# A change to a kernel

A Trainium2 kernel in Tile. Each change is traced through the code before it is run; then its result is given, and at the end why.

## The inputs

From the reference program:

~~~python
D_MODEL = 1024
BATCH = 1
SEQ = 1024
DEPTH = 1
GRID_W = 64
CTX_LEN = 256
N_DIR = 2
RET_HEADS = 4
RET_DK = 128
RET_DV = 128
RET_WIDTH = RET_HEADS * RET_DV
RET_CHUNK = 128
RWKV_HEADS = 8
RWKV_N = 64
RWKV_WIDTH = RWKV_HEADS * RWKV_N
DECAY_LORA = 32
AAA_LORA = 32
GATE_LORA = 96
D_FF = 2816
N_MOD = 9
ROPE_BASE = 10000.0
NORM_EPS = 1e-6
RET_GN_EPS = 1e-5
RWKV_GN_EPS = 64e-5
IN_SPLITS = (RET_WIDTH, 2 * RET_WIDTH, 3 * RET_WIDTH, 4 * RET_WIDTH,
             4 * RET_WIDTH + RWKV_WIDTH, 4 * RET_WIDTH + 2 * RWKV_WIDTH, 4 * RET_WIDTH + 3 * RWKV_WIDTH,
             4 * RET_WIDTH + 3 * RWKV_WIDTH + D_MODEL)
IN_WIDTH = 4 * RET_WIDTH + 3 * RWKV_WIDTH + 2 * D_MODEL
kernel_name = 'hybrid_retention_rwkv7_macaron_dit'
_first_inputs = setup_inputs
_narrow_inputs = setup_inputs
~~~

The reference program's inputs, by name, type and shape:

~~~text
x: float32 [1, 1024, 1024]
c: float32 [1, 1024]
ctx: float32 [1, 256, 1024]
c_ctx: float32 [1024]
w_mod: float32 [1, 1024, 9216]
b_mod: float32 [1, 9216]
g_ffn1: float32 [1, 1024]
ffn1_w_gate: float32 [1, 1024, 2816]
ffn1_w_up: float32 [1, 1024, 2816]
ffn1_w_down: float32 [1, 2816, 1024]
g_mix: float32 [1, 1024]
w_in: float32 [1, 1024, 5632]
ret_decay_logit: float32 [1, 2, 4]
w_ret_o: float32 [1, 512, 1024]
rwkv_mu_rkv: float32 [1, 3, 512]
rwkv_mu_x: float32 [1, 3, 1024]
rwkv_w0: float32 [1, 2, 512]
rwkv_w1: float32 [1, 2, 1024, 32]
rwkv_w2: float32 [1, 2, 32, 512]
rwkv_a0: float32 [1, 2, 512]
rwkv_a1: float32 [1, 2, 1024, 32]
rwkv_a2: float32 [1, 2, 32, 512]
rwkv_g1: float32 [1, 1024, 96]
rwkv_g2: float32 [1, 96, 512]
rwkv_k_k: float32 [1, 512]
rwkv_k_a: float32 [1, 512]
rwkv_r_k: float32 [1, 8, 64]
rwkv_ln_w: float32 [1, 512]
rwkv_ln_b: float32 [1, 512]
w_rwkv_o: float32 [1, 512, 1024]
w_out: float32 [1, 1024, 1024]
g_ffn2: float32 [1, 1024]
ffn2_w_gate: float32 [1, 1024, 2816]
ffn2_w_up: float32 [1, 1024, 2816]
ffn2_w_down: float32 [1, 2816, 1024]
g_final: float32 [1024]
~~~

## The kernel

This version passes the check below. Parts that the changes do not touch are left out, as marked.

~~~python
import math
from contextlib import ExitStack
import numpy as np
import concourse.bass as bass
import concourse.tile as tile
from concourse import mybir
from concourse.masks import make_identity
from concourse._compat import with_exitstack
F32 = mybir.dt.float32
F32R = mybir.dt.float32r
AF = mybir.ActivationFunctionType
ALU = mybir.AluOpType
PSUM = bass.MemoryType.PSUM
P = 128
D = 1024
KT = 8
TL = 1024
TC = 256
T = TL + TC
# ... lines 20 to 23 left out
class Kern:
# ... lines 25 to 38 left out
    def wpools(self, ctx, nraw, nsplit, parts=1, **k):
        self.wraw = ctx.enter_context(self.tc.tile_pool(name="wraw", bufs=nraw, **k))
        self.wspl = ctx.enter_context(self.tc.tile_pool(name="wspl", bufs=nsplit, **k))
        self.parts = parts
    def unit(self, src, shape=1):
        nc = self.nc
        hi = self.wspl.tile([P, 1024], F32R, tag="whi", name="whi")
        lo = self.wspl.tile([P, 1024], F32R, tag="wlo", name="wlo")
        n, k = 1024 // self.parts, shape // self.parts
        for i in range(self.parts):
            raw = self.wraw.tile([P, n], F32, tag="wraw", name="wraw")
            if shape == 1:
                nc.sync.dma_start(out=raw, in_=src)
            else:
                nc.sync.dma_start(out=raw.rearrange("p (k c) -> p k c", k=k), in_=src[:, i * k:(i + 1) * k])
            s = slice(i * n, (i + 1) * n)
            nc.scalar.activation(hi[:, s], raw, AF.Copy)
            nc.gpsimd.tensor_tensor(out=lo[:, s], in0=raw, in1=hi[:, s].bitcast(F32), op=ALU.subtract)
        return hi, lo
    def cols(self, w, c0):
        return self.unit(w[:, c0:c0 + P].rearrange("(k p) c -> p k c", p=P), KT)
    def mm3(self, ps, w, ws, x, xs, start, stop, full=None):
        mm = self.nc.tensor.matmul
        xs = (full, xs) if full else xs
        mm(ps, w[0][:, ws], x[0][xs], start=start, stop=False)
        mm(ps, w[0][:, ws], x[1][xs], start=False, stop=False)
        mm(ps, w[1][:, ws], x[0][xs], start=False, stop=stop)
# ... lines 66 to 86 left out
        ps = pp.tile([P, 512], F32, tag="nps", name="nps")
# ... lines 88 to 93 left out
    def modulate(self, h, u, c0, n, rb, sc, sh, pool, nt=4):
        nc = self.nc
        for k in range(KT):
            t = pool.tile([P, 512], F32, tag="nt", name="nt", bufs=nt)[:, :n]
            nc.vector.scalar_tensor_tensor(out=t, in0=h[:, k, c0:c0 + n], scalar=sc[:, k:k + 1], in1=rb, op0=ALU.mult, op1=ALU.mult)
            hi, lo = u[0][:, k, :n], u[1][:, k, :n]
# ... lines 100 to 111 left out
        for nm, n in names:
# ... lines 113 to 117 left out
        ps = pp.tile([P, 512], F32, tag="tp", name="vps")
# ... lines 119 to 122 left out
        for nm, n in names:
# ... lines 124 to 127 left out
        ps = [pm.tile([P, 512], F32, tag="modr%d" % j, name="modr%d" % j) for j in range(2)]
# ... lines 129 to 166 left out
                st["ps"] = pp.tile([P, 512], F32, tag=tag, name="modps")
# ... lines 168 to 190 left out
    def ffn(self, ctx, u, h, groups, wg, wu, wd, gates, G, extra=(), done=None, cut=512, **where):
        nc, tc = self.nc, self.tc
        hp = ctx.enter_context(tc.tile_pool(name="hid", bufs=G + 1, **where))
# ... lines 194 to 198 left out
        def hidden(g_, u_, grp):
# ... lines 200 to 209 left out
            hl = hp.tile([P, n], F32R, tag="hl%d" % c0, name="hl")
            nc.vector.tensor_tensor(out=hl, in0=s, in1=hh.bitcast(F32), op=ALU.subtract)
            return hh, hl
        def down(fs, grp, o=0, w=None):
            c0, n, v = grp
            w = w or n
            for m in range(KT):
                ps = pd.tile([P, 512], F32, tag="psd", name="psd")[:, :w]
                for i, (wd_, hid) in enumerate(fs):
                    self.mm3(ps, wd_, slice(m * P, (m + 1) * P), hid, slice(o, o + w), i == 0, i == len(fs) - 1, full=slice(None))
                hs = h[:, m, c0 + o:c0 + o + w]
                nc.vector.scalar_tensor_tensor(out=hs, in0=ps, scalar=gates()[v][:, m:m + 1], in1=hs, op0=ALU.mult, op1=ALU.add)
        cols = lambda f: (self.cols(wg, f * P), self.cols(wu, f * P))
        rows = lambda f: self.unit(wd[f * P:(f + 1) * P, :])
        pend, ready = [], None
        for f in range(NF - G):
            g_, u_ = cols(f)
            hid = [hidden(g_, u_, grp) for grp in groups]
# ... lines 228 to 230 left out
            if ready:
                for gi, grp in enumerate(groups):
                    down([(d, x[gi]) for d, x in ready], grp)
                ready = None
            pend.append((d_, hid))
# ... lines 236 to 248 left out
        for gi, grp in enumerate(groups):
            hid = []
            for j, (g_, u_) in enumerate(gu):
                hid.append(hidden(g_, u_, grp))
                if ready and j == 0:
                    for i, x in enumerate(groups):
# ... lines 255 to 260 left out
            todo.append((grp, list(zip(ds, hid))))
        finish(*todo.pop())
    def start(self, ctx, h, u):
        nc, tc, a = self.nc, self.tc, self.a
        sp = ctx.enter_context(tc.tile_pool(name="s0", bufs=2, side="right"))
        sm = ctx.enter_context(tc.tile_pool(name="s0w", bufs=1))
        pp = ctx.enter_context(tc.tile_pool(name="s0p", bufs=2, space=PSUM, side="right"))
        pm = ctx.enter_context(tc.tile_pool(name="s0m", bufs=1, space=PSUM))
        self.columns([("c", 8), ("c_ctx", 8)], sp, pp, nc.scalar, "vecc")
        self.cs = self.keep.tile([P, KT, 2], F32, tag="cs", name="cs")
# ... lines 271 to 273 left out
        def tokens(c0, j):
            tb = c0 // P + j
            xt = sp.tile([P, D], F32, tag="xt", name="xt")
            src = a["x"][0, tb * P:(tb + 1) * P, :] if tb < 8 else a["ctx"][0, (tb - 8) * P:(tb - 7) * P, :]
# ... lines 278 to 280 left out
            for half in range(2):
# ... lines 282 to 288 left out
                else:
                    nc.scalar.activation(to, of, AF.Copy)
# ... lines 291 to 299 left out
        for c0, n, v in GROUPS:
# ... lines 301 to 306 left out
    def ffn1(self, ctx, h, u, done):
        nc, tc, a = self.nc, self.tc, self.a
        gates, now = [], []
        sx = ctx.enter_context(ExitStack())
        def pools(name, bufs):
            now[:] = [sx.enter_context(tc.tile_pool(name=name, bufs=bufs, side="right")), sx.enter_context(tc.tile_pool(name=name + "p", bufs=1, space=PSUM, side="right"))]
        def swap():
            sx.close()
            pools("n2", 1)
        pools("modp", 3)
        def gate1():
            for p in self.mod_dve(2, 2, *now, "mps"):
                p()
            for v in range(2):
                g = self.keep.tile([P, 8], F32, tag="g1_%d" % v, name="g1_%d" % v)
                nc.vector.tensor_scalar(out=g, in0=self.mods[2][v], scalar1=0.5, scalar2=None, op0=ALU.mult)
                gates.append(g)
        side = [gate1]
        for ch in range(3, 9):
            side += self.mod_dve(ch, 2 if ch < 5 else 1, *now, "mps")
        side.append(swap)
# ... lines 328 to 333 stand in the diff
class Mixer:
    def __init__(self, K, cst):
        self.K, self.nc, self.tc, self.a, self.cst = K, K.nc, K.tc, K.a, cst
        self.dram = {}
    def scratch(self, ctx):
        pool = ctx.enter_context(self.tc.tile_pool(name="dram", bufs=1, space=bass.MemoryType.DRAM))
        for nm, shape in (("h", [P, KT, TL]), ("r", [4, P, TL]), ("k", [4, P, T]), ("v", [4, P, T]), ("kk", [4, P, T]), ("wa", [P, T]),
                          ("g", [4, P, TL]), ("q", [4, P, TL]), ("rk", [4, P, T]), ("rv", [4, P, T]), ("sg", [4, P, TL]),
                          ("gret", [KT, P, TL]), ("grw", [KT, P, TL]), ("ro", [4, P, TL]), ):
            self.dram[nm] = pool.tile(shape, F32, tag=nm, name="d_" + nm)
        for i in range(2):
            self.dram["u", i] = pool.tile([P, KT, T], F32, tag="u%d" % i, name="d_u%d" % i)
        for p in range(8):
            for nm, shape in (("bv", [4, P, P]), ("y", [P, 512]), ("rw", [4, P, P])):
                self.dram[nm, p] = pool.tile(shape, F32, tag=nm + str(p), name="d_" + nm + str(p))
    def split(self, hi, lo, src, eng=None):
        nc = self.nc
        nc.scalar.activation(hi, src, AF.Copy)
        (eng or nc.vector).tensor_tensor(out=lo, in0=src, in1=hi.bitcast(F32), op=ALU.subtract)
    def zero_pads(self, pad):
        nc = self.nc
        nc.gpsimd.memset(pad[:, 0:1], 0.0)
        nc.gpsimd.memset(pad[:, TL + 1:TL + 3], 0.0)
        nc.gpsimd.memset(pad[:, PADW - 1:PADW], 0.0)
    def lora(self, u, pool, pp, pk):
        nc, K, a = self.nc, self.K, self.a
        late = []
        mx = K.vec["rwkv_mu_x"]
        for part in range(2):
            ncol = P if part == 0 else 96
            groups = ALL if part == 0 else LAT
            raw = pool.tile([P, KT, P], F32, tag="lraw", name="lraw", bufs=1)[:, :, :ncol]
            if part == 0:
                for z in range(2):
                    for i, nm in enumerate(("rwkv_w1", "rwkv_a1")):
                        c0 = i * 64 + z * 32
                        nc.sync.dma_start(out=raw[:, :, c0:c0 + 32], in_=a[nm][0, z].rearrange("(k p) c -> p k c", p=P))
# ... lines 371 to 373 left out
            wb = pool.tile([P, KT, P], F32, tag="lwb", name="lwb", bufs=1)[:, :, :ncol]
            for k in range(KT):
# ... lines 376 to 378 left out
            wa = pool.tile([P, KT, P], F32, tag="lwa", name="lwa", bufs=1)[:, :, :ncol]
            nc.vector.scalar_tensor_tensor(out=wa, in0=wb, scalar=-2.0, in1=raw, op0=ALU.mult, op1=ALU.add)
            sp = []
            for w, nm in ((wa, "a"), (wb, "b")):
                hi = K.wspl.tile([P, KT, P], F32R, tag="whi", name="lhi")[:, :, :ncol]
                lo = K.wspl.tile([P, KT, P], F32R, tag="wlo", name="llo")[:, :, :ncol]
                self.split(hi, lo, w, nc.gpsimd)
                sp.append((hi, lo))
            def pr(ps, w, c0, n):
                for k in range(KT):
                    us = (slice(None), k, slice(0, n))
                    nc.tensor.matmul(ps, w[0][:, k], u[c0][0][us], start=k == 0, stop=False)
                    nc.tensor.matmul(ps, w[0][:, k], u[c0][1][us], start=False, stop=False)
                    nc.tensor.matmul(ps, w[1][:, k], u[c0][0][us], start=False, stop=k == KT - 1)
            pad = pool.tile([P, PADW], F32, tag="pad", name="lpad")[:ncol]
            self.zero_pads(pad)
            for c0, n in groups:
                ps = pp.tile([P, 512], F32, tag="mm", name="lps")[:ncol, :n]
                pr(ps, sp[1], c0, n)
                nc.scalar.activation(pad[:, pcol(c0):pcol(c0) + n], ps, AF.Copy)
            if part:
                g2 = pool.tile([P, 512], F32, tag="lt", name="g2")[:96]
                nc.sync.dma_start(out=g2, in_=a["rwkv_g2"][0])
                g2h, g2l = (pool.tile([P, 512], F32R, tag="g2" + s, name="g2" + s, bufs=1)[:96] for s in "hl")
                self.split(g2h, g2l, g2)
            for c0, n in groups:
                ps = pp.tile([P, 512], F32, tag="mm", name="lps")[:ncol, :n]
# ... lines 406 to 408 left out
                nc.vector.tensor_tensor(out=t, in0=pad[:, q0 - 1:q0 - 1 + n], in1=pad[:, q0 + 1:q0 + 1 + n], op=ALU.add)
                nc.vector.tensor_tensor(out=t, in0=t, in1=ps, op=ALU.add)
                if part == 0:
                    nc.scalar.activation(t[:64], t[:64], AF.Tanh)
                    nc.sync.dma_start(out=self.dram["wa"][:, c0:c0 + n], in_=t)
                    continue
                nc.scalar.activation(t, t, AF.Sigmoid)
                th, tl = (pool.tile([P, 512], F32R, tag="lg" + s, name="lg" + s)[:96] for s in "hl")
                self.split(th, tl, t)
                def out(c0=c0, n=n, th=th, tl=tl):
                    for hp in range(4):
                        ps = pk.tile([P, 512], F32, tag="kk", name="gps")
                        hs = slice(hp * P, (hp + 1) * P)
                        for j, (x, y) in enumerate(((g2h, th), (g2h, tl), (g2l, th))):
                            nc.tensor.matmul(ps, x[:, hs], y, start=j == 0, stop=j == 2)
                        o = pool.tile([P, 512], F32, tag="lo", name="lo")
                        nc.scalar.activation(o, ps, AF.Copy)
                        nc.sync.dma_start(out=self.dram["g"][hp, :, c0:c0 + n], in_=o)
                late.append(out)
        return late
    def rkv(self, u, pool, pp, pk):
        nc, K, a = self.nc, self.K, self.a
        mu = K.vec["rwkv_mu_rkv"]
        om = K.keep.tile([P, 12], F32, tag="om", name="om")
        nc.vector.tensor_scalar(out=om, in0=mu, scalar1=-1.0, scalar2=1.0, op0=ALU.mult, op1=ALU.add)
# ... lines 434 to 436 left out
        def heads(j, nm):
            for hp in range(4):
                groups = LAT if j == 0 else ALL
# ... lines 440 to 442 left out
                for c0, n in groups:
                    ps = pp.tile([P, 512], F32, tag="mm", name="rps")[:, :n]
                    K.proj(ps, w, u[c0], n)
                    nc.scalar.activation(pad[:, pcol(c0):pcol(c0) + n], ps, AF.Copy)
                s = pool.tile([P, T], F32, tag="rs", name="rs", bufs=3)
                c = j * 4 + hp
                for t0, n in ((0, TL), (TL, TC))[:1 if j == 0 else 2]:
                    o = pcol(t0)
                    sv, pv = s[:, t0:t0 + n], pad[:, o:o + n]
                    nc.vector.tensor_tensor(out=sv, in0=pad[:, o - 1:o - 1 + n], in1=pad[:, o + 1:o + 1 + n], op=ALU.add)
                    nc.scalar.activation(pv, pv, AF.Copy, scale=om[:, c:c + 1])
                    nc.vector.scalar_tensor_tensor(out=sv, in0=sv, scalar=hm[:, c:c + 1], in1=pv, op0=ALU.mult, op1=ALU.add)
                    nc.sync.dma_start(out=self.dram[nm][hp, :, t0:t0 + n], in_=sv)
                if late:
                    late.pop(0)()
                if j == 1:
                    late.append(lambda hp=hp, s=s: self.unit_keys(hp, s, pool, pk))
# ... lines 460 to 465 left out
    def unit_keys(self, hp, k, pool, pp):
        nc, K = self.nc, self.K
        kc = K.vec["rwkv_k_k"][:, hp:hp + 1]
        for c0, n in ALL:
            ks = k[:, c0:c0 + n]
            sq, x, y = (pool.tile([P, 512], F32, tag="kk%d" % i, name="kk%d" % i, bufs=1)[:, :n] for i in range(3))
            nc.scalar.activation(sq, ks, AF.Square, scale=kc)
# ... lines 473 to 479 left out
            nc.vector.tensor_scalar(out=x, in0=x, scalar1=-0.5, scalar2=1.5, op0=ALU.mult, op1=ALU.add)
            nc.vector.tensor_tensor(out=y, in0=y, in1=x, op=ALU.mult)
            nc.vector.scalar_tensor_tensor(out=y, in0=ks, scalar=kc, in1=y, op0=ALU.mult, op1=ALU.mult)
            nc.sync.dma_start(out=self.dram["kk"][hp, :, c0:c0 + n], in_=y)
    def groups(self, which, u, here=False):
        for c0, n in which:
            for k in range(KT):
                for i in range(2):
                    if not here:
                        self.nc.sync.dma_start(out=u[i][:, k, :n].bitcast(F32), in_=self.dram["u", i][:, k, c0:c0 + n])
            yield c0, n, u
            here = False
    def block(self, u, n, col, pp):
        ps = pp.tile([P, 512], F32, tag="f", name="fps")[:, :n]
        self.K.proj(ps, self.K.cols(self.a["w_in"][0], col), u, n)
# ... lines 495 to 501 stand in the diff
                for k in ("cos", "sin"):
                    cs[k] = pool.tile([P, 512], F32, tag=k, name=k, bufs=1)
                    nc.sync.dma_start(out=cs[k], in_=a["cst_" + k][:, c0:c0 + n])
            for hd in range(4):
                for i, nm in enumerate(("q", "rk", "rv", "sg")):
                    if i in (0, 3) and not lat:
                        continue
                    ps = self.block(u, n, 512 * i + hd * P, pp)
                    t = pool.tile([P, 512], F32, tag="gs", name="gs")[:, :n]
                    if i == 3:
                        nc.scalar.activation(t, ps, AF.Tanh, scale=0.5)
                        nc.vector.scalar_tensor_tensor(out=t, in0=t, scalar=1.0, in1=ps, op0=ALU.add, op1=ALU.mult)
                    else:
                        nc.scalar.activation(t, ps, AF.Copy)
                    if i < 2 and lat:
                        sw = pool.tile([P, 512], F32, tag="rsw", name="rsw", bufs=1)
                        for b in range(0, P, 64):
                            nc.sync.dma_start(out=sw[b:b + 32], in_=t[b + 32:b + 64])
                            nc.sync.dma_start(out=sw[b + 32:b + 64], in_=t[b:b + 32])
                        nc.gpsimd.tensor_tensor(out=sw, in0=sw, in1=cs["sin"], op=ALU.mult)
                        nc.vector.tensor_tensor(out=t, in0=t, in1=cs["cos"], op=ALU.mult)
# ... lines 523 to 529 stand in the diff
                    g = pool.tile([P, 512], F32, tag="gs", name="gs")
                    self.nc.scalar.activation(g, ps, AF.Tanh, scale=0.5)
                    self.nc.sync.dma_start(out=self.dram[nm][m, :, c0:c0 + n], in_=g)
def host_consts():
    f = np.float32
    t = np.arange(TL)
    inv = (f(10000.0) ** (-np.arange(32, dtype=f) / f(32))).astype(f)
    cos, sin = np.empty((P, TL), f), np.empty((P, TL), f)
    for b, pos in ((0, t // 64), (64, t % 64)):
        ang = (pos.astype(f)[None, :] * inv[:, None]).astype(f)
        c, s = np.cos(ang).astype(f), np.sin(ang).astype(f)
        cos[b:b + 32] = cos[b + 32:b + 64] = c
# ... lines 542 to 551 left out
    for z in range(2):
        ta, tr = (t if z == 0 else 63 - t), t
        ja, jr = (j if z == 0 else 63 - j), j
        for e in range(2):
            A, R = slice(ab(e), ab(e) + 64), slice(64 - ab(e), 128 - ab(e))
# ... lines 557 to 565 left out
class Rwkv(Mixer):
    def consts_b(self, keep):
        nc, K, a, cst = self.nc, self.K, self.a, self.cst
# ... lines 569 to 574 left out
        nc.vector.tensor_scalar(out=self.ka2[:, 4:8], in0=v["rwkv_k_a"], scalar1=-1.0, scalar2=1.0, op0=ALU.mult, op1=ALU.add)
# ... lines 576 to 589 left out
    def prep(self, s, z, ring, tmp, pp):
        nc, K = self.nc, self.K
        TT = nc.vector.tensor_tensor
        p = PAIRS[z][s]
        lat, t0 = p < 8, p * P
        v4 = lambda x: x.rearrange("p h (c t) -> p h c t", t=C)
        wat = tmp.tile([P, P], F32, tag="wat", name="wat")
        nc.sync.dma_start(out=wat, in_=self.dram["wa"][:, t0:t0 + P])
        d = {}
        for nm in ("r", "k", "v", "kk")[0 if lat else 1:]:
            d[nm] = tmp.tile([P, 4, P], F32, tag="in_" + nm, name="in_" + nm)
            nc.sync.dma_start(out=d[nm], in_=self.dram[nm][:, :, t0:t0 + P].rearrange("h p t -> p h t"))
        w = tmp.tile([P, 8, 65], F32, tag="w", name="w", bufs=2)
        wi = tmp.tile([P, 8, 65], F32, tag="wi", name="wi", bufs=2)
        ta = tmp.tile([P, 4, P], F32, tag="ta", name="ta", bufs=2)
        m = tmp.tile([P, 4, P], F32, tag="m", name="m", bufs=2)
        pad, o = (0, 1) if z == 0 else (64, 0)
        for i in range(2):
            ps = pp.tile([P, 4, P], F32, tag="mm", name="l2ps")
            rs = slice(64 * i + 32 * z, 64 * i + 32 * z + 32)
            for hp in range(4):
                nc.tensor.matmul(ps[:, hp], self.w2[rs, hp * P:(hp + 1) * P], wat[rs], start=True, stop=True, tile_position=(rs.start, 0))
            for hp in range(4):
                b = self.hw0[:, 8 * i + 4 * z + hp:8 * i + 4 * z + hp + 1]
                nc.scalar.activation((ta if i else m)[:, hp], ps[:, hp], AF.Tanh, scale=0.5, bias=b)
        nc.scalar.activation(ta, ta, AF.Identity, scale=-0.5, bias=self.cc[:, 2:3])
# ... lines 616 to 618 left out
        for x, sgn in ((w, 0), (wi, 1)):
            nc.gpsimd.memset(x[:, :, pad:pad + 1], 0.0)
            nc.scalar.activation(x[:, :, o:o + C], th, AF.Exp, scale=(0.5 if sgn else -0.5) * CE, bias=self.cc[:, sgn:sgn + 1])
            x = rev(x.rearrange("p c t -> p (c t)"))
            nc.vector.tensor_tensor_scan(x, x, one, 0.0, op0=ALU.mult, op1=ALU.add)
# ... lines 624 to 626 left out
        bk = tmp.tile([P, 4, 4, C], F32, tag="bk", name="bk")
# ... lines 628 to 634 left out
        for hp in range(4):
            nc.scalar.activation(m[:, hp], ta[:, hp], AF.Identity, scale=self.ka2[:, hp:hp + 1], bias=self.ka2[:, 4 + hp:5 + hp])
# ... lines 637 to 644 left out
            pss = [pp.tile([P, 2, 2, P], F32, tag="mm", name="gps") for h in range(2)]
# ... lines 646 to 662 left out
            ps = pp.tile([P, 4, P], F32, tag="mm", name="bops")
# ... lines 664 to 670 left out
            ps = pp.tile([P, 2, 2, P], F32, tag="mm", name="btps")
# ... lines 672 to 676 left out
        ps = pp.tile([P, 4, P], F32, tag="mm", name="vtps")
# ... lines 678 to 707 left out
    def join(self, g, tmp, pq):
        nc, K = self.nc, self.K
        tt = tmp.tile([P, 8, 32], F32, tag="tt", name="tt")
        for e in range(2):
            of, os = ab(e), ab(e) + 32
            rf, rs = slice(of, of + 32), slice(os, os + 32)
# ... lines 714 to 721 left out
            for q in range(8):
                nc.tensor.matmul(psx[rf, q], tt[rs, q], gb(rs, q, rs), start=True, stop=True, tile_position=(os, of))
            nc.vector.tensor_copy(out=g[rf, e, :, :, rs].rearrange("p a b t -> p (a b) t"), in_=psx[rf])
    def chain(self, un, z, y, first, last, tmp, ps_):
        nc = self.nc
        p, ar, g, bt, wv, pc = (un[k] for k in ("p", "ar", "g", "bt", "wv", "pc"))
        mm = nc.tensor.matmul
        hc = [slice(64 * h, 64 * h + 64) for h in range(2)]
# ... lines 730 to 732 left out
        for e in (0, 1) if z == 0 else (1, 0):
            A, R = slice(ab(e), ab(e) + 64), slice(64 - ab(e), 128 - ab(e))
            q = ps_.tile([P, 4, P], F32, tag="q", name="q")
            qr, ac = (slice(0, P), slice(0, P)) if lat else (A, A)
            for hp in range(4):
                mm(q[qr, hp], ar[:, hp, e, ac], S[:, hp], start=hp == 0, stop=False)
            for hp, h in every:
                mm(q[A, hp, hc[h]], g[R, e, hp, h, A], wv[R, hp, e, hc[h]], start=False, stop=(hp, h) == (3, 1))
            qa = tmp.tile([P, 4, P], F32, tag="qa", name="qa")
            nc.scalar.activation(qa[A], q[A], AF.Copy)
            us = ps_.tile([P, 4, P], F32, tag="us", name="u")
            for hp, h in every:
                mm(us[A, hp, hc[h]], g[A, e, hp, h, A], qa[A, hp, hc[h]], start=True, stop=True)
            nc.scalar.activation(wv[A, :, e], us[A], AF.Copy)
            if not (last and e == 1 - z):
                st = us.rearrange("p h v -> p (h v)")[:, :256].rearrange("p (h v) -> p h v", h=4)
                for hp, h in every:
                    mm(st[hc[h], hp], bt[:, hp, e, hc[h]], wv[:, hp, e, hc[h]], start=True, stop=True)
                for h in range(2):
                    nc.gpsimd.tensor_tensor(out=S[hc[h], :, hc[h]], in0=S[hc[h], :, hc[h]], in1=pc[hc[h], e::2].unsqueeze(2).to_broadcast([64, 4, 64]), op=ALU.mult)
                for h in range(2):
                    nc.vector.tensor_tensor(out=S[hc[h], :, hc[h]], in0=S[hc[h], :, hc[h]], in1=st[hc[h]], op=ALU.add)
            if lat:
                for hp, h in every:
                    mm(q[R, hp, hc[h]], g[:, e, hp, h, R], wv[:, hp, e, hc[h]], start=False, stop=(hp, h) == (3, 1))
                if first:
                    nc.scalar.activation(y[R], f4(q[R]), AF.Copy)
                else:
                    nc.vector.tensor_tensor(out=y[R], in0=y[R], in1=f4(q[R]), op=ALU.add)
            yield
    def readout(self, p, y, tmp, pp):
        nc, K = self.nc, self.K
        t0 = p * P
        b3 = [P, 8, 64]
        y3 = y.rearrange("p (h v) -> p h v", v=64)
        mu = tmp.tile([P, 8], F32, tag="ymu", name="ymu")
        nc.vector.tensor_reduce(out=mu, in_=y3, axis=mybir.AxisListType.X, op=ALU.add)
        nc.vector.tensor_scalar(out=mu, in0=mu, scalar1=1.0 / 64, scalar2=None, op0=ALU.mult)
        nc.vector.tensor_tensor(out=y3, in0=y3, in1=mu.unsqueeze(2).to_broadcast(b3), op=ALU.subtract)
        sq = tmp.tile(b3, F32, tag="ysq", name="ysq", bufs=1)
        nc.scalar.activation(sq, y3, AF.Square)
        var = tmp.tile([P, 8], F32, tag="yvar", name="yvar")
        nc.vector.tensor_reduce(out=var, in_=sq, axis=mybir.AxisListType.X, op=ALU.add)
        nc.vector.tensor_scalar(out=var, in0=var, scalar1=1.0 / 64, scalar2=64e-5, op0=ALU.mult, op1=ALU.add)
        rs = K.rsqrt(tmp, var, 8, "yr")
        nc.vector.tensor_tensor(out=y3, in0=y3, in1=rs.unsqueeze(2).to_broadcast(b3), op=ALU.mult)
        ps = pp.tile([P, 4, P], F32, tag="us", name="ytps")
# ... lines 780 to 782 left out
        for hp in range(4):
            nc.vector.tensor_scalar(out=o[:, hp], in0=ps[:, hp], scalar1=K.vec["rwkv_ln_w"][:, hp:hp + 1], scalar2=K.vec["rwkv_ln_b"][:, hp:hp + 1], op0=ALU.mult, op1=ALU.add)
        x = y.rearrange("p (h t) -> p h t", h=4)
        for src, op in ((self.dram["bv", p], ALU.add), (self.dram["g"][:, :, t0:t0 + P], ALU.mult)):
            nc.sync.dma_start(out=x, in_=src.rearrange("h p t -> p h t"))
            nc.gpsimd.tensor_tensor(out=o, in0=o, in1=x, op=op)
        nc.sync.dma_start(out=self.dram["rw", p].rearrange("h p t -> p h t"), in_=o)
    def recurrences(self, ctx):
        nc, tc = self.nc, self.tc
        pool = lambda nm, bufs, **k: ctx.enter_context(tc.tile_pool(name=nm, bufs=bufs, **k))
        tmp, ring, ct = pool("btmp", 1), pool("bring", 4), pool("bct", 2)
        self.scr = pool("bscr", 2, space=bass.MemoryType.DRAM)
        pp, pc = (pool(nm, 2, space=PSUM) for nm in ("bpp", "bpc"))
        items = [(s, z) for s in range(10) for z in range(2)]
        un, seen = {}, set()
        def ready(i):
            s, z = items[i]
            un[i] = self.prep(s, z, ring, tmp, pp)
            self.inverse(un[i]["g"], nc.vector, tmp)
# ... lines 802 to 804 left out
        for s in range(10):
            old, ys, late, runs = late, [], [], []
            for z in range(2):
                u = un[2 * s + z]
                p, y = u["p"], None
                if p < 8:
                    y = ct.tile([P, 512], F32, tag="y", name="y", bufs=3)
                    if p in seen:
                        nc.sync.dma_start(out=y, in_=self.dram["y", p])
                    ys.append((p, y))
                runs.append(self.chain(u, z, y, p not in seen, s == 9, ct, pc))
                self.join(u["g"], tmp, pc)
                next(runs[z])
            for p, y in old:
                self.readout(p, y, ct, pc)
            for x in runs:
                next(x)
            for p, y in ys:
                if p in seen:
                    late.append((p, y))
                else:
                    nc.sync.dma_start(out=self.dram["y", p], in_=y)
                    seen.add(p)
            for i in (2 * s + 3, 2 * s + 4):
                if i < 20:
# ... lines 830 to 853 stand in the diff
        nc.scalar.dma_start(out=x, in_=a["ret_decay_logit"][0].rearrange("z h -> (z h)").unsqueeze(0).to_broadcast([P, 8]))
        t = [pool.tile([P, 8], F32, tag="gt%d" % i, name="gt%d" % i) for i in range(5)]
        nc.vector.scalar_tensor_tensor(out=t[0], in0=x, scalar=-1.0, in1=x, op0=ALU.mult, op1=ALU.min)
        nc.scalar.activation(t[0], t[0], AF.Exp)
        nc.vector.tensor_scalar(out=t[1], in0=t[0], scalar1=1.0, scalar2=None, op0=ALU.add)
        nc.scalar.activation(t[2], t[1], AF.Ln)
        nc.vector.tensor_scalar(out=t[1], in0=t[1], scalar1=-1.0, scalar2=None, op0=ALU.add)
        nc.vector.tensor_scalar(out=t[3], in0=t[1], scalar1=0.0, scalar2=None, op0=ALU.is_equal)
        nc.vector.tensor_tensor(out=t[2], in0=t[2], in1=t[3], op=ALU.add)
        nc.vector.tensor_tensor(out=t[1], in0=t[1], in1=t[3], op=ALU.add)
        nc.vector.reciprocal(out=t[4], in_=t[1])
        nc.vector.tensor_tensor(out=t[2], in0=t[2], in1=t[4], op=ALU.mult)
        nc.vector.tensor_tensor(out=t[2], in0=t[2], in1=t[0], op=ALU.mult)
        lg = keep.tile([P, 8], F32, tag="lg", name="lg")
        nc.vector.scalar_tensor_tensor(out=lg, in0=x, scalar=0.0, in1=t[2], op0=ALU.min, op1=ALU.subtract)
        self.dchunk = keep.tile([P, 8], F32, tag="dchunk", name="dchunk")
        nc.scalar.activation(self.dchunk, lg, AF.Exp, scale=128.0)
        ks = 128 ** -0.5
        cst = {}
        for k in ("idx", "dqe", "dif", "tri"):
            cst[k] = pool.tile(list(a["cst_" + k].shape), F32, tag="c_" + k, name="c_" + k)
            nc.scalar.dma_start(out=cst[k], in_=a["cst_" + k])
        self.dk = keep.tile([P, 8], F32, tag="dk", name="dk")
        for z in range(2):
            nc.scalar.activation(self.dk[:, 4 * z:4 * z + 4], lg[:, 4 * z:4 * z + 4], AF.Exp, scale=cst["idx"][:, z:z + 1])
        nc.vector.tensor_scalar(out=self.dk, in0=self.dk, scalar1=ks, scalar2=None, op0=ALU.mult)
        self.dq, self.gm = [], []
        for hd in range(4):
            row = []
            for z in range(2):
                d = keep.tile([P, P], F32, tag="dq%d_%d" % (z, hd), name="dq%d_%d" % (z, hd))
                nc.scalar.activation(d, cst["dqe"][:, z], AF.Exp, scale=lg[:, 4 * z + hd:4 * z + hd + 1])
                row.append(d)
            self.dq.append(row)
            m = keep.tile([P, P], F32, tag="gm%d" % hd, name="gm%d" % hd)
            m2 = pool.tile([P, P], F32, tag="gm2", name="gm2")
            for z, o in ((0, m), (1, m2)):
                nc.scalar.activation(o, cst["dif"][:, z], AF.Exp, scale=lg[:, 4 * z + hd:4 * z + hd + 1])
                nc.vector.scalar_tensor_tensor(out=o, in0=o, scalar=ks, in1=cst["tri"][:, z], op0=ALU.mult, op1=ALU.mult)
            nc.vector.tensor_tensor(out=m, in0=m, in1=m2, op=ALU.add)
            self.gm.append(m)
    def retention(self, hd, pool, pp):
        nc, K = self.nc, self.K
        four = lambda nm: pp.tile([P, 4, P], F32, tag="f", name=nm)
        q = pool.tile([P, TL], F32, tag="rq", name="rq")
        k = pool.tile([P, T], F32, tag="rk", name="rk")
        vt = pool.tile([P, 10, P], F32, tag="rkt", name="rvt", bufs=2)
        sg = pool.tile([P, TL], F32, tag="rsg", name="rsg")
        nc.sync.dma_start(out=vt, in_=self.dram["rv"][hd].rearrange("p (b t) -> p b t", t=P))
        for x, nm in ((k, "rk"), (q, "q"), (sg, "sg")):
            nc.sync.dma_start(out=x, in_=self.dram[nm][hd])
        blocks = [(b0, min(4, 10 - b0)) for b0 in range(0, 10, 4)]
        vh = pool.tile([P, 10, P], F32, tag="rv", name="rv")
        for b0, nb in blocks:
# ... lines 908 to 910 left out
            nc.scalar.activation(vh[:, b0:b0 + nb], ps[:, :nb], AF.Copy)
        kt = [pool.tile([P, 10, P], F32, tag="rkt", name="rkt", bufs=2) for z in range(2)]
        for b0, nb in blocks:
# ... lines 914 to 916 left out
            for z in range(2):
                nc.scalar.activation(kt[z][:, b0:b0 + nb], ps[:, :nb], AF.Copy, scale=self.dk[:, 4 * z + hd:4 * z + hd + 1])
        st = [pool.tile([P, 8, P], F32, tag="rst%d" % z, name="rst%d" % z) for z in range(2)]
        for z, seq in enumerate(([8, 9] + list(range(7)), [9, 8] + list(range(7, 0, -1)))):
            cur = None
            for s0 in range(0, 9, 4):
                ps = four("stps")
                for j, c in enumerate(seq[s0:s0 + 4]):
                    nc.tensor.matmul(ps[:, j], kt[z][:, c], vh[:, c], start=True, stop=True)
                for j in range(min(4, 9 - s0)):
                    s = s0 + j
# ... lines 928 to 930 left out
                    else:
                        dst = st[z][:, (s - 1) if z == 0 else (8 - s)]
                        nc.vector.scalar_tensor_tensor(out=dst, in0=cur, scalar=self.dchunk[:, 4 * z + hd:4 * z + hd + 1], in1=ps[:, j], op0=ALU.mult, op1=ALU.add)
# ... lines 934 to 936 left out
        for c0 in (0, 4):
# ... lines 938 to 942 left out
            nc.vector.tensor_tensor(out=pm, in0=ps, in1=self.gm[hd].unsqueeze(1).to_broadcast([P, 4, P]), op=ALU.mult)
            qd = [pool.tile([P, 4, P], F32, tag="rqd%d" % z, name="rqd") for z in range(2)]
            for z, eng in ((0, nc.vector), (1, nc.gpsimd)):
                eng.tensor_tensor(out=qd[z], in0=q4, in1=self.dq[hd][z].unsqueeze(1).to_broadcast([P, 4, P]), op=ALU.mult)
# ... lines 947 to 951 left out
            nc.scalar.activation(yt[:, c0:c0 + 4], py, AF.Copy)
# ... lines 953 to 956 left out
        ve = pool.tile([P, 8], F32, tag="rve", name="rve")
        nc.vector.tensor_scalar(out=ve, in0=mv[:, :, 1], scalar1=1e-5, scalar2=None, op0=ALU.add)
        rs = K.rsqrt(pool, ve, 8, "rr")
        nc.vector.tensor_scalar(out=rs, in0=rs, scalar1=0.5, scalar2=None, op0=ALU.mult)
        for c0 in (0, 4):
            ps = four("ytps")
            for j in range(4):
                c = c0 + j
                nc.vector.tensor_scalar(out=yt[:, c], in0=yt[:, c], scalar1=mv[:, c, 0:1], scalar2=rs[:, c:c + 1], op0=ALU.subtract, op1=ALU.mult)
                nc.tensor.transpose(ps[:, j], yt[:, c], K.ident)
            cs = slice(c0 * P, (c0 + 4) * P)
# ... lines 968 to 1006 stand in the diff
            ws = [(m, K.cols(self.a["w_out"][0], m * P)) for m in ms]
            for c0, n in LAT:
                for m, w in ws:
                    hs = h[:, m, c0:c0 + n]
                    nc.sync.dma_start(out=hs, in_=self.dram["h"][:, m, c0:c0 + n])
                    ps = pp.tile([P, 512], F32, tag="mm", name="ops")
                    K.proj(ps, w, u[c0], n)
                    nc.vector.scalar_tensor_tensor(out=hs, in0=ps, scalar=K.mods[5][0][:, m:m + 1], in1=hs, op0=ALU.mult, op1=ALU.add)
                if ms[-1] == KT - 1:
                    done(c0, n)
    def final(self, h, out, c0, n, pool, pn, pp, gf):
        nc, K = self.nc, self.K
        nb = n // P
        r = K.inv_rms(K.sum_squares(h, c0, n, pool, pn), nb, pool)
        for b in range(nb):
            o = pool.tile([P, 2, 512], F32, tag="o", name="o", bufs=2)
            t0 = c0 + b * P
            for half in range(2):
                ps = pp.tile([P, 512], F32, tag="gu", name="fps")
                for j in range(4):
                    nc.tensor.transpose(ps[:, j * P:(j + 1) * P], h[:, half * 4 + j, t0:t0 + P], K.ident)
                nc.vector.scalar_tensor_tensor(out=o[:, half], in0=ps, scalar=r[:, b:b + 1], in1=gf[:, half * 512:half * 512 + 512], op0=ALU.mult, op1=ALU.mult)
            nc.sync.dma_start(out=out[0, t0:t0 + P, :], in_=o.rearrange("p a b -> p (a b)"))
@with_exitstack
def tile_kernel(ctx, tc, a, out):
    nc = tc.nc
    K = Kern(tc, a)
    K.mods, K.vec = {}, {}
    M = Rest(K, {})
    M.scratch(ctx)
    K.keep = ctx.enter_context(tc.tile_pool(name="keep", bufs=1))
    K.ident = K.keep.tile([P, P], F32, tag="ident", name="ident")
    make_identity(nc, K.ident)
    K.ones = K.keep.tile([P, 2], F32, tag="ones", name="ones")
    nc.vector.memset(K.ones, 1.0)
    def consts(names, pool):
        for k in names:
            t = pool.tile(list(a["cst_" + k].shape), F32, tag="c_" + k, name="c_" + k)
            nc.scalar.dma_start(out=t, in_=a["cst_" + k])
            M.cst[k] = t
    right = lambda ctx, nm: ctx.enter_context(tc.tile_pool(name=nm, bufs=1, side="right"))
    left = lambda ctx, nm, bufs=1: ctx.enter_context(tc.tile_pool(name=nm, bufs=bufs))
    banks = lambda ctx, nm, bufs, **k: ctx.enter_context(tc.tile_pool(name=nm, bufs=bufs, space=PSUM, **k))
    hl = lambda pool, c0, n, t="": (pool.tile([P, KT, n], F32R, tag="uh" + t, name="uh"), pool.tile([P, KT, n], F32R, tag="ul" + t, name="ul"))
    s0, s1, s2 = ExitStack(), ExitStack(), ExitStack()
    u0 = right(s0, "u0")
    u = {0: hl(u0, 0, 512)}
    p1 = right(s1, "u1")
    for c0, n, v in GROUPS[1:]:
        u[c0] = hl(p1, c0, n, str(c0))
    h = right(s2, "h").tile([P, KT, T], F32, tag="h", name="h")
    K.wpools(s1, 2, 4)
    with ExitStack() as s:
        K.start(s, h, u)
    def mixer_in(pool, pp, c0, n):
        v = 0 if c0 < TL else 1
        if v == 0:
            nc.sync.dma_start(out=M.dram["h"][:, :, c0:c0 + n], in_=h[:, :, c0:c0 + n])
# ... lines 1065 to 1068 left out
        for i in range(2):
            nc.sync.dma_start(out=M.dram["u", i][:, :, c0:c0 + n], in_=u[c0][i].bitcast(F32))
    with ExitStack() as s:
        K.ffn1(s, h, u, mixer_in)
    s2.close()
    with ExitStack() as s:
        pp, pk = banks(s, "app", 6), banks(s, "apk", 2)
        kp, sp = left(s, "ak"), left(s, "a1", 2)
        consts(("blk",), kp)
        M.rkv(u, sp, pp, pk)
    s1.close()
    with ExitStack() as s:
        pf = banks(s, "bpf", 2, side="right")
        with ExitStack() as s1:
            kp = left(s1, "bk")
# ... lines 1084 to 1100 stand in the diff
    w2, (K.wraw, K.wspl) = (K.wraw, K.wspl), w1
    n3, n3p = left(s3, "n3"), banks(s3, "n3p", 2, side="right")
    sc = K.scale_of(K.vec["g_ffn2"], K.mods[7][0], "sc3")
    g2 = K.keep.tile([P, 8], F32, tag="g2", name="g2")
    nc.vector.tensor_scalar(out=g2, in0=K.mods[8][0], scalar1=0.5, scalar2=None, op0=ALU.mult)
    M.residual(u, h, pp, lambda c0, n: K.modulate(h, u[c0], c0, n, K.norm_rows(h, c0, n, n3, n3p), sc, K.mods[6][0], n3, 3))
    K.wraw, K.wspl = w2
    sw.close()
    s1.close()
    s3.close()
    with ExitStack() as s:
        fp, pn = left(s, "ftmp"), banks(s, "fpp", 1)
        gf = fp.tile([P, D], F32, tag="gf", name="gf")
        nc.scalar.dma_start(out=gf, in_=a["g_final"].unsqueeze(0).to_broadcast([P, D]))
        K.ffn(s, u, h, GROUPS[:2], a["ffn2_w_gate"][0], a["ffn2_w_up"][0], a["ffn2_w_down"][0], lambda: [g2], 2,
              done=lambda c0, n: M.final(h, out, c0, n, fp, pn, K.pg, gf), cut=256, side="right")
    s2.close()
    rs.close()
_INS = ["x", "c", "ctx", "c_ctx", "w_mod", "b_mod", "g_ffn1", "ffn1_w_gate", "ffn1_w_up", "ffn1_w_down", "g_mix", "w_in",
        "ret_decay_logit", "w_ret_o", "rwkv_mu_rkv", "rwkv_mu_x", "rwkv_w0", "rwkv_w1", "rwkv_w2", "rwkv_a0", "rwkv_a1",
        "rwkv_a2", "rwkv_g1", "rwkv_g2", "rwkv_k_k", "rwkv_k_a", "rwkv_r_k", "rwkv_ln_w", "rwkv_ln_b", "w_rwkv_o", "w_out",
        "g_ffn2", "ffn2_w_gate", "ffn2_w_up", "ffn2_w_down", "g_final"]
def kernel(**inputs):
# ... lines 1124 to 1137 left out
    out = nc.dram_tensor("out_0_dram", (1, TL, D), F32, kind="ExternalOutput").ap()
# ... lines 1139 to 1142 left out
~~~

## The check

Each version is built for the chip and then run in the instruction-level simulator with its race detector on. The run must end, and the outputs must be finite and agree with the reference within bounds. A version can fail by a data race, a semaphore race, a deadlock, NaN or inf, wrong values, a read of memory that it has not written, or a refusal by the build. The simulator fills memory that was never written with NaN and refuses most reads of bytes that still belong to an earlier tile. Tile gives a tile its slot at its first write; tiles of one tag take their slots in the order in which the code first writes them, while other ready work may be reordered; a deadlock over slots is found when the kernel is built. The race detector takes semaphore waits and drains, with what follows from them, as order. Queue order serves between TensorE's matmuls and transposes, except in the row-tile case below; on another engine it does not order a compute instruction's write after an earlier compute instruction's read, whatever the distance. It also counts as data races, when nothing orders them, two engines on one PSUM bank and 32-partition quadrant, reads included; two matmuls from different row tiles of one tiling mode into one bank and quadrant; and two Pool instructions in which different Q7 cores both read or both write the same 16 partitions, the cores being counted from each operand's start partition. A wait on an engine's compute instruction covers its earlier compute instructions. Most reads of SBUF or PSUM bytes last written under another tensor's name are refused, padding included.

## Change 1, to the kernel above

~~~diff
--- before.py
+++ after.py
@@ -328,6 +328,7 @@
         self.ffn(ctx, u, h, GROUPS, a["ffn1_w_gate"][0], a["ffn1_w_up"][0], a["ffn1_w_down"][0], lambda: gates, 1, side, lambda c0, n: done(*now, c0, n))
 LAT = ((0, 512), (512, 512))
 ALL = ((0, 512), (512, 512), (1024, 256))
+TURN = (ALL[0], ALL[2], ALL[1])
 PADW = 1284
 def pcol(c0):
     return c0 + 1 if c0 < TL else c0 + 3
@@ -495,7 +496,7 @@
         return ps
     def qkvg(self, u, pool, pp):
         nc, a = self.nc, self.a
-        for c0, n, u in self.groups(ALL, u, True):
+        for c0, n, u in self.groups(TURN, u, True):
             lat = c0 < TL
             if lat:
                 cs = {}
@@ -523,7 +524,7 @@
                         nc.vector.tensor_tensor(out=t, in0=t, in1=sw, op=ALU.add)
                     nc.sync.dma_start(out=self.dram[nm][hd, :, c0:c0 + n], in_=t)
     def gates(self, u, pool, pp):
-        for c0, n, u in self.groups(LAT, u):
+        for c0, n, u in self.groups(LAT[::-1], u, True):
             for m0, nm in ((3584, "gret"), (4608, "grw")):
                 for m in range(8):
                     ps = self.block(u, n, m0 + m * P, pp)
@@ -830,24 +831,19 @@
                     ready(i)
         for p, y in late:
             self.readout(p, y, ct, pc)
-    def fill(self, su, u, pf):
+    def fill(self, u, pf):
         rpool = lambda ctx, nm, bufs: ctx.enter_context(self.tc.tile_pool(name=nm, bufs=bufs, side="right"))
-        with ExitStack() as s1:
-            self.K.wpools(s1, 2, 2, 2, side="right")
-            self.qkvg(u, rpool(s1, "qkvg", 2), pf)
-        su.close()
-        with ExitStack() as s1:
-            rk = rpool(s1, "rkeep", 1)
-            with ExitStack() as s2:
-                self.gammas(rk, rpool(s2, "gtmp", 1))
-            rt = rpool(s1, "rtmp", 1)
-            for hd in range(4):
-                self.retention(hd, rt, pf)
-        with ExitStack() as s1:
-            up = rpool(s1, "u", 1)
-            u = [up.tile([P, KT, 512], F32R, tag="u" + s, name="u" + s) for s in "hl"]
-            self.K.wpools(s1, 2, 2, 2, side="right")
-            self.gates(u, rpool(s1, "gates", 2), pf)
+        for f in (self.qkvg, self.gates):
+            with ExitStack() as s1:
+                self.K.wpools(s1, 2, 2, 2, side="right")
+                f(u, rpool(s1, f.__name__, 2), pf)
+    def retentions(self, ctx, pp):
+        rpool = lambda nm, bufs: ctx.enter_context(self.tc.tile_pool(name=nm, bufs=bufs, side="right"))
+        rk = rpool("rkeep", 1)
+        self.gammas(rk, rk)
+        rt = rpool("rtmp", 1)
+        for hd in range(4):
+            self.retention(hd, rt, pp)
     def gammas(self, keep, pool):
         nc, a = self.nc, self.a
         x = keep.tile([P, 8], F32, tag="gx", name="gx")
@@ -968,39 +964,44 @@
             nc.vector.tensor_tensor(out=sg[:, cs], in0=sg[:, cs], in1=ps.rearrange("p c t -> p (c t)"), op=ALU.mult)
             nc.sync.dma_start(out=self.dram["ro"][hd, :, cs], in_=sg[:, cs])
 class Rest(Rwkv):
-    def merge(self, u, ctx):
-        nc, tc, K, a = self.nc, self.tc, self.K, self.a
-        big, pool, pp = ctx
-        hl = lambda nm: (big.tile([P, 4, TL], F32R, tag=nm + "h", name=nm + "h"), big.tile([P, 4, TL], F32R, tag=nm + "l", name=nm + "l"))
-        ro, rw = hl("ro"), hl("rw")
-        for x, nm in ((ro, "ro"), (rw, "rw")):
-            for c0, n in LAT:
-                for k in range(4):
-                    t = pool.tile([P, 512], F32, tag="t0", name="t0")
-                    if nm == "ro":
-                        nc.sync.dma_start(out=t, in_=self.dram[nm][k, :, c0:c0 + n])
-                    else:
-                        for j in range(4):
-                            nc.sync.dma_start(out=t[:, j * P:(j + 1) * P], in_=self.dram[nm, c0 // P + j][k])
-                    self.split(x[0][:, k, c0:c0 + n], x[1][:, k, c0:c0 + n], t)
+    def heads_in(self, nm, big, pool):
+        x = big.tile([P, 4, TL], F32R, tag="h", name=nm + "h"), big.tile([P, 4, TL], F32R, tag="l", name=nm + "l")
+        for c0, n in LAT:
+            for k in range(4):
+                t = pool.tile([P, 512], F32, tag="t0", name="t0")
+                if nm == "ro":
+                    self.nc.sync.dma_start(out=t, in_=self.dram[nm][k, :, c0:c0 + n])
+                else:
+                    for j in range(4):
+                        self.nc.sync.dma_start(out=t[:, j * P:(j + 1) * P], in_=self.dram[nm, c0 // P + j][k])
+                self.split(x[0][:, k, c0:c0 + n], x[1][:, k, c0:c0 + n], t)
+        return x
+    def heads_out(self, x, wo, gate, pool, pp, out):
+        nc, K = self.nc, self.K
         for m in range(KT):
             if m % 2 == 0:
-                ws = [K.unit(a[nm][0][:, m * P:(m + 2) * P].rearrange("(k p) c -> p k c", p=P), 4) for nm in ("w_ret_o", "w_rwkv_o")]
+                w = K.unit(self.a[wo][0][:, m * P:(m + 2) * P].rearrange("(k p) c -> p k c", p=P), 4)
             for c0, n in LAT:
-                ts = []
-                for nm, w, x in (("gret", ws[0], ro), ("grw", ws[1], rw)):
-                    gt = pool.tile([P, 512], F32, tag=nm, name=nm)
-                    nc.sync.dma_start(out=gt, in_=self.dram[nm][m, :, c0:c0 + n])
-                    ps = pp.tile([P, 512], F32, tag="mm", name="rwps")
-                    for k in range(4):
-                        o = k * 256 + m % 2 * P
-                        K.mm3(ps, w, slice(o, o + P), x, (slice(None), k, slice(c0, c0 + n)), k == 0, k == 3)
-                    nc.vector.scalar_tensor_tensor(out=gt, in0=gt, scalar=1.0, in1=ps, op0=ALU.add, op1=ALU.mult)
-                    ts.append(gt)
-                nc.vector.tensor_tensor(out=ts[0], in0=ts[0], in1=ts[1], op=ALU.add)
-                hi, lo = (x[:, m] for x in u[c0])
-                nc.scalar.activation(hi, ts[0], AF.Copy, scale=0.5)
-                nc.vector.scalar_tensor_tensor(out=lo, in0=ts[0], scalar=0.5, in1=hi.bitcast(F32), op0=ALU.mult, op1=ALU.subtract)
+                gt = pool.tile([P, 512], F32, tag="gt", name=gate)
+                nc.sync.dma_start(out=gt, in_=self.dram[gate][m, :, c0:c0 + n])
+                ps = pp.tile([P, 512], F32, tag="mm", name="rwps")
+                for k in range(4):
+                    o = k * 256 + m % 2 * P
+                    K.mm3(ps, w, slice(o, o + P), x, (slice(None), k, slice(c0, c0 + n)), k == 0, k == 3)
+                out(m, c0, n, gt, ps)
+    def merge_rwkv(self, h, big, pool, pp):
+        def out(m, c0, n, gt, ps):
+            self.nc.vector.scalar_tensor_tensor(out=h[:, m, c0:c0 + n], in0=gt, scalar=1.0, in1=ps, op0=ALU.add, op1=ALU.mult)
+        self.heads_out(self.heads_in("rw", big, pool), "w_rwkv_o", "grw", pool, pp, out)
+    def merge_ret(self, h, u, big, pool, pp):
+        nc = self.nc
+        def out(m, c0, n, gt, ps):
+            nc.vector.scalar_tensor_tensor(out=gt, in0=gt, scalar=1.0, in1=ps, op0=ALU.add, op1=ALU.mult)
+            nc.vector.tensor_tensor(out=gt, in0=gt, in1=h[:, m, c0:c0 + n], op=ALU.add)
+            hi, lo = (x[:, m] for x in u[c0])
+            nc.scalar.activation(hi, gt, AF.Copy, scale=0.5)
+            nc.vector.scalar_tensor_tensor(out=lo, in0=gt, scalar=0.5, in1=hi.bitcast(F32), op0=ALU.mult, op1=ALU.subtract)
+        self.heads_out(self.heads_in("ro", big, pool), "w_ret_o", "gret", pool, pp, out)
     def residual(self, u, h, pp, done):
         nc, K = self.nc, self.K
         for ms in ((0, 1), (2, 3, 4), (5, 6, 7)):
@@ -1084,17 +1085,21 @@
             consts(("blk", "msk"), kp)
             M.consts_b(kp)
             M.recurrences(s1)
-        M.fill(s0, u[0], pf)
-        s1, s2 = ExitStack(), ExitStack()
-        pp = banks(s1, "cpp", 6)
-        m_in = left(s2, "cbig"), left(s2, "ctmp", 2), pp
-        rs, sw = ExitStack(), ExitStack()
-        h = right(rs, "h").tile([P, KT, TL], F32, tag="h", name="h")
-        pool = right(rs, "u")
-        u = {c0: hl(pool, c0, n, str(c0)) for c0, n in LAT}
-        K.wpools(sw, 2, 3, side="right")
-        M.merge(u, m_in)
-        s2.close()
+        M.fill(u[0], pf)
+        s0.close()
+    s1, s2, sw, rs = ExitStack(), ExitStack(), ExitStack(), ExitStack()
+    pp = banks(s1, "cpp", 4)
+    h = right(rs, "h").tile([P, KT, TL], F32, tag="h", name="h")
+    tmp, rw = left(s2, "ctmp", 3), left(s2, "crw")
+    with ExitStack() as s:
+        M.retentions(s, banks(s, "rp", 4))
+        K.wpools(s, 2, 3, side="right")
+        M.merge_rwkv(h, rw, tmp, pp)
+    pool = right(rs, "u")
+    u = {c0: hl(pool, c0, n, str(c0)) for c0, n in LAT}
+    K.wpools(sw, 2, 3, side="right")
+    M.merge_ret(h, u, left(s2, "cro"), tmp, pp)
+    s2.close()
     w1 = K.wraw, K.wspl
     s2, s3 = ExitStack(), ExitStack()
     K.wpools(s2, 2, 6)
~~~

### Trace

1. The diff, hunk by hunk.
 - `TURN = (ALL[0], ALL[2], ALL[1])` gives the order (0,512), (1024,256), (512,512).
 - `qkvg` walks `TURN` with `here=True`. `gates` walks `LAT[::-1]` with `here=True` on the same `u`.
 - `fill` no longer takes `su`. It loops over `qkvg` and `gates`, each with fresh `wpools(2, 2, 2)` and a pool named by `f.__name__`.
 - `retentions` is new. It opens `rkeep`, calls `self.gammas(rk, rk)`, opens `rtmp` and runs four heads with PSUM pool `pp`. The pool `gtmp` is gone.
 - `merge` is split into `heads_in`, `heads_out`, `merge_rwkv` and `merge_ret`. Tags are `h`, `l`, `t0`, `gt`, PSUM `mm`. The rwkv half goes through `h`.
 - The driver closes `s0` itself, leaves the `bpf` scope earlier, and opens `cpp` with 4 banks and `rp` with 4.

2. Does each group see its own columns in `u`? In `qkvg`, trip 1 is (0,512) with `here` True, so there is no load; `u[0]` holds columns 0..511. Then `here = False`. Trip 2 loads 1024..1279 into `u[i][:, k, :256]`, and trip 3 loads 512..1023 in full. `gates` starts at (512,512) with no load, which is exactly what trip 3 left. Its second trip loads 0..511 from `self.dram["u", i]`, written in `mixer_in`. This closes on `for c0, n, u in self.groups(LAT[::-1], u, True):`.

3. Does the context trip in the middle use rotary tiles? `cs` is set under `if lat:`, and its printed use stands under `if i < 2 and lat`. On trip 2, `i in (0, 3) and not lat` skips q and sg, and the rotation is not entered. On trip 3 `cs = {}` is rebuilt, with `cos` and `sin` at `bufs=1` released by trip 1. No stale use.

4. Pool nesting. `fill` opens and closes its right-side pools above `u0`, then `s0.close()` removes `u0`. `rs` opens `h` on the right. `retentions` and `wpools(s, ...)` stack above it and close with `s`. Only then come `u` in `rs` and the pools of `sw`. The order is last in, first out.

5. PSUM banks. `cpp` uses tag `mm` with 4 bufs and `rp` uses tag `f` (from `four`) with 4 bufs: 8 banks of 8. The tags of left-out retention lines are not visible. After `s` closes, 4 remain, and `n3p` adds 2.

6. SBUF at the widest merge, in bytes per partition.
 - `h`: 8·1024·4 = 32768.
 - `u`: two groups × two parts × 8·512·4 = 65536.
 - `wraw`: 2·4096 = 8192; `wspl`: 2 tags·3·4096 = 24576.
 - `ctmp`: tags `t0` and `gt`, 3·2048 each = 12288.
 - `crw`: 32768; `cro`: 32768.
 - The sum is 208896, plus `keep`.

 The removed `merge` had `cbig` 65536, `ctmp` 3 tags·2·2048 = 12288, and the same `h`, `u` and weight pools: 208896 as well. `keep` gains no printed tile, so this peak is equal to that of a version that built.

7. Now `gammas(rk, rk)`. Parameters `keep` and `pool` become one pool with `bufs=1`. Do any tags from the two families coincide?
 - `keep` tags: `gx`, `lg`, `dchunk`, `dk`, `dq%d_%d`, and `tag="gm%d" % hd`, that is `gm0`, `gm1`, `gm2`, `gm3`.
 - `pool` tags: `gt0`..`gt4`, `c_idx`, `c_dqe`, `c_dif`, `c_tri`, and `tag="gm2"` for `m2`.

 The name `gm2` is in both lists. In the kernel above these were different pools (`rkeep` and `gtmp`), so the equal names did not meet. Now they share a single slot.

8. The head loop by hand, with the slot of `gm2`.
 - hd=0: `m` takes `gm0`. `m2` takes the only `gm2` slot at its first write, the z=1 activation. `nc.vector.tensor_tensor(out=m, in0=m, in1=m2, op=ALU.add)` is its last access, so the slot is released.
 - hd=1: `m` takes `gm1`. `m2` takes `gm2` again and is released after its add.
 - hd=2: `m = keep.tile([P, P], F32, tag="gm%d" % hd, ...)` is now also tag `gm2`. In `for z, o in ((0, m), (1, m2))`, z=0 writes `m` first, so `m` owns the slot. z=1 runs `nc.scalar.activation(o, cst["dif"][:, z], AF.Exp, ...)` into `m2`, a different tile of tag `gm2`, and must wait until `m` is released.

9. Can `m` be released before that write? The release follows all accessors of `m`. These include the add, which reads `in1=m2`, and `self.gm[hd].unsqueeze(1)` in `retention` for head 2. The add needs `m2` written; `m2` needs the slot; the slot needs the add done. That is a cycle.

 Could reordering help, with `m2` written first? Tiles of one tag are first written in code order, and z=0 precedes z=1. Even with `m2` first, the add needs both tiles alive while one slot exists. No schedule escapes.

10. Remaining places, briefly. `merge_rwkv` writes every `h[:, m, c0:c0 + n]` for m=0..7 and both `LAT` groups before `merge_ret` reads the same slices, so no unwritten read. `heads_in` in `crw` and `cro` uses tags `h` and `l` in separate pools. The `scalar_tensor_tensor` calls read at most one PSUM operand (`ps`) on VectorE, within the limit the Trainium skill's PSUM page sets. `residual` overwrites `h` by DMA after `merge_ret` read it, a dependency on the same tile that Tile tracks. `f.__name__` exists on a bound method.

11. Weighing. The column order, pool nesting, banks and SBUF peak close. The one fault is the merged tag `gm2` with one slot and two tiles that a single instruction needs together, at hd=2. It is certain on every schedule and is met while the kernel is built, before any value is simulated. The forecast is a slot deadlock reported by the build.

Verdict before the run: it deadlocks (chance of passing: 3 in 100).

### Result

The version deadlocked.

~~~text
DeadlockException: Deadlock detected!
Tile gm2_20008 (needed by I-20011, InstActivation from kernel.py::887) is waiting for a slot of tag 'gm2' (without tag= or offset=, a tile's tag is its name) of pool 'rkeep' (bufs=1); all of that tag's slots are held by gm2_20007.
Tile rq_20634 (needed by I-20640, InstDMACopy from kernel.py::900) is waiting for a slot of tag 'rq' (without tag= or offset=, a tile's tag is its name) of pool 'rtmp' (bufs=1); all of that tag's slots are held by rq_20432.
Tile rqd_20570 (needed by I-20572, InstTensorTensor from kernel.py::942) is waiting for a slot of tag 'rqd0' of pool 'rtmp' (bufs=1); all of that tag's slots are held by rqd_20533.
Tile rqd_20571 (needed by I-20573, InstTensorTensor from kernel.py::942) is waiting for a slot of tag 'rqd1' of pool 'rtmp' (bufs=1); all of that tag's slots are held by rqd_20534.
Tile gret_21298 (needed by I-21299, InstDMACopy from kernel.py::986) is waiting for a slot of tag 'gt' of pool 'ctmp' (bufs=3); all of that tag's slots are held by gret_21241, gret_21260, gret_21279.
Tile rsg_20637 (needed by I-20641, InstDMACopy from kernel.py::900) is waiting for a slot of tag 'rsg' (without tag= or offset=, a tile's tag is its name) of pool 'rtmp' (bufs=1); all of that tag's slots are held by rsg_20435.
Tile whi_21481 (needed by I-21485, InstActivation from kernel.py::55) is waiting for a slot of tag 'whi' (without tag= or offset=, a tile's tag is its name) of pool 'wspl' (bufs=3); all of that tag's slots are held by whi_21235, whi_21317, whi_21399.
Tile wraw_21590 (needed by I-21591, InstDMACopy from kernel.py::53) is waiting for a slot of tag 'wraw' (without tag= or offset=, a tile's tag is its name) of pool 'wraw' (bufs=2); all of that tag's slots are held by wraw_21483, wraw_21584.
If the tiles on a line above must be live at the same time, raise bufs= for their tag or give some of them another tag.
  line 1144, in kernel: with _tile.TileContext(nc, schedule_with_timeline_sim=True) as tc:
~~~

## Trying a fix

Steps 7 to 9 found this fault: `gm2_20007` is head 2's `m`, tagged `"gm%d" % hd`, and `gm2_20008` is its `m2`. Both want the single slot of tag `gm2` in `rkeep`, the one pool that `gammas(rk, rk)` gets as both `keep` and `pool`. A tag of its own for `m2` suffices.

~~~diff
--- before.py
+++ after.py
@@ -883,5 +883,5 @@
             self.dq.append(row)
             m = keep.tile([P, P], F32, tag="gm%d" % hd, name="gm%d" % hd)
-            m2 = pool.tile([P, P], F32, tag="gm2", name="gm2")
+            m2 = pool.tile([P, P], F32, tag="gmtmp", name="gmtmp")
             for z, o in ((0, m), (1, m2)):
                 nc.scalar.activation(o, cst["dif"][:, z], AF.Exp, scale=lg[:, 4 * z + hd:4 * z + hd + 1])
~~~

`m` and `m2` of head 2 then hold separate slots, and `m2` still reuses one slot from head to head after each add. The other printed tags of `gammas` are distinct. The new tag costs 512 bytes per partition in `rkeep`, which closes before the widest merge. The waits on `rq`, `rqd0`, `gt`, `whi` and `wraw` look like followers of the stalled head 2. The remaining risk is a second fault hidden behind the build's refusal. Chance of passing: 88 in 100.

The patched version passed the check.

The run confirms that the build orders every instruction and that race, value and space checks pass; on a chip the patched version was not run. The patch cures the fault. It adds no order and gives up 512 bytes per partition in `rkeep`, while `gammas(rk, rk)` stays.

## Why change 1 failed

The deciding rule, from the code and the message: tiles that must be live at once cannot outnumber the slots of their tag in a pool; here one instruction needs two, and `bufs=1` gives one slot. Before the change `m` came from `rkeep` and `m2` from `gtmp`, and the two pools kept the equal names apart. A tag belongs to its pool, so `self.gammas(rk, rk)` took that protection away.

On a chip. The build stops while the instructions are being ordered, so no program exists and nothing reaches a chip.

The trace in hindsight. Steps 7 to 9 decided it, and they hold: the two tag lists, the meeting of `gm2` at `hd` = 2, and the add that needs both tiles. Recounted, step 6 gives 208896 on both sides, and step 5 gives 4 + 4 = 8 banks. Step 5 rests on left-out `retention` lines for its PSUM tags, as it says. The patched version, which differs only in the tag and name of `m2`, settles the doubts on column order, pool nesting, banks and space within this check. The trace named no second fault, and the run showed none.

To carry over. When two pools are merged into one, list every tag of both families with formatted tags expanded over the loop, and look for one that has more simultaneously live tiles than its `bufs` gives slots.
